# A change to a kernel

A Trainium2 kernel in raw Bass. Each change is traced through the code before it is run; then its result is given, and at the end why.

## The inputs

From the reference program:

~~~python
D_MODEL = 1024
BATCH = 1
SEQ = 1024
DEPTH = 1
CHUNK = 64
D_MIX = D_MODEL
SB_HEADS = 8
SB_HEAD_DIM = 64
D_SB = SB_HEADS * SB_HEAD_DIM
CONV_GROUPS = 8
D_CONV = D_MIX - D_SB
CONV_WIDTH = 3
Q_BLOCK = 128
D_IN_PROJ = 3 * D_SB + 3 * D_CONV
PEER_HEADS = 8
N_KEYS = 128
N_EXPERTS = N_KEYS * N_KEYS
D_KEY = 256
D_HALF = D_KEY // 2
TOPK_HALF = 16
TOPK = 16
TOKEN_BLOCK = 128
EPS = 1e-6
kernel_name = "hymba_stickbreak_shortconv_peer_block"
_drawn_inputs = setup_inputs
def setup_inputs(seed: int = 0) -> dict:
    key = jax.random.key(seed)
    ks = jax.random.split(key, 16)
    f32 = jnp.float32
    def gain(k, n):
        return (1.0 + 0.02 * jax.random.normal(k, (DEPTH, n))).astype(f32)
    return {
        "x": jax.random.normal(ks[0], (BATCH, SEQ, D_MODEL), f32),
        "norm1_g": gain(ks[1], D_MODEL),
        "w_in": jax.random.normal(ks[2], (DEPTH, D_MODEL, D_IN_PROJ), f32) * D_MODEL ** -0.5,
        "q_norm_g": gain(ks[3], SB_HEAD_DIM),
        "k_norm_g": gain(ks[4], SB_HEAD_DIM),
        "conv_w": jax.random.normal(ks[5], (DEPTH, CONV_WIDTH, D_CONV), f32) * CONV_WIDTH ** -0.5,
        "sb_out_g": gain(ks[6], D_SB),
        "conv_out_g": gain(ks[7], D_CONV),
        "w_out": jax.random.normal(ks[8], (DEPTH, D_MIX, D_MODEL), f32) * D_MIX ** -0.5,
        "norm2_g": gain(ks[9], D_MODEL),
        "peer_w_q": jax.random.normal(ks[10], (DEPTH, D_MODEL, PEER_HEADS * D_KEY), f32) * D_MODEL ** -0.5,
        "peer_sub_keys": jax.random.normal(ks[11], (DEPTH, 2, N_KEYS, D_HALF), f32) * D_HALF ** -0.5,
        "peer_u": jax.random.normal(ks[12], (DEPTH, N_EXPERTS, D_MODEL), f32) * D_MODEL ** -0.5,
        "peer_v": jax.random.normal(ks[13], (DEPTH, N_EXPERTS, D_MODEL), f32) * 0.5,
    }
def setup_inputs(seed=0):
    import zlib
    import numpy as np
    out = dict(_drawn_inputs(seed))
    spreads = {}
    factors = {'q_norm_g': 11.161,
     'k_norm_g': 15.521,
     'conv_out_g': 2.81,
     'sb_out_g': 5.178,
     'norm2_g': 3.55}
    for name, (base, spread) in spreads.items():
        noise = np.random.default_rng([zlib.crc32(name.encode()), seed]).standard_normal(out[name].shape)
        drawn = base * np.exp(spread * noise) if base else spread * noise
        out[name] = __import__('jax').numpy.asarray(drawn.astype(out[name].dtype))
    for name, factor in factors.items():
        out[name] = (out[name] * factor).astype(out[name].dtype)
    return out
~~~

## The kernel

This version passes the check below. Parts that the changes do not touch are left out, as marked.

~~~python
from contextlib import ExitStack
import concourse.bass as bass
from concourse import mybir
F32 = mybir.dt.float32
BF16 = mybir.dt.bfloat16
U32 = mybir.dt.uint32
I32 = mybir.dt.int32
ALU = mybir.AluOpType
ACT = mybir.ActivationFunctionType
AX_X = mybir.AxisListType.X
P = 128
D = 1024
S = 1024
BLOCKS = S // P
KD = D // P
HEADS = 8
DH = 64
DSB = HEADS * DH
CH = DSB // P
SCALE = DH ** -0.5
PH = 8
TOPK = 16
NKEYS = 128
PICKS = PH * TOPK
GROUP = 4
GROUPS = PICKS // GROUP
U_SLOTS = 8
V_SLOTS = 16
W_SLOTS = 4
PIECES = 48
PIECE_Q, PIECE_K, PIECE_V, PIECE_XC, PIECE_C, PIECE_B, PIECE_OUT, PIECE_PEER = 0, 4, 8, 12, 16, 20, 24, 32
EPS = 1e-6
# ... lines 33 to 40 stand in the diff
        def sb(name, shape, dt=F32):
            return ctx.enter_context(nc.sbuf_tensor(name, shape, dt))
        def ps(name, shape):
            return ctx.enter_context(nc.psum_tensor(name, shape, F32))
        def sem(name):
            return ctx.enter_context(nc.semaphore(name))
# ... lines 47 to 49 left out
        kT = sb("kT", [P, CH, S])
        vals_sb = sb("vals_sb", [P, BLOCKS, DSB])
        x_next = sb("x_next", [P, D])
        x_mix = sb("x_mix", [P, D])
        h_next = sb("h_next", [P, D])
        h_mix = sb("h_mix", [P, D])
        hT = sb("hT", [P, KD, P])
        g2_all = sb("g2_all", [P, D])
        ra = sb("ra", [P, S + 1])
        rb = sb("rb", [P, S])
        rc = sb("rc", [P, S])
        rd = sb("rd", [P, S])
        band = sb("band", [P, S + 7 * P], BF16)
        qT = sb("qT", [P, CH, P])
        uT = sb("uT", [P, CH, P + 2])
        cvT = sb("cvT", [P, CH, P])
        sbT = sb("sbT", [P, CH, P])
        diag = sb("diag", [P, 2, GROUP, P])
        keysT = sb("keysT", [P, 2 * NKEYS])
        ident = sb("ident", [P, P])
        ones = sb("ones", [P, 1])
        chan_sb = sb("chan_sb", [P, C_END])
        iota_i = sb("iota_i", [P, TOPK], I32)
        iota_f = sb("iota_f", [P, TOPK])
        top_v = sb("top_v", [P, 2 * PH, TOPK])
        top_i = sb("top_i", [P, 2 * PH, TOPK], U32)
        sum_v = sb("sum_v", [P, PH, TOPK])
        sum_p = sb("sum_p", [P, PH, TOPK], U32)
        top_f = rd[:, 0:256].rearrange("p (c k) -> p c k", c=2 * PH)
        pos = rd[:, 256:512].bitcast(U32).rearrange("p (i k) -> p i k", i=2)
        pos_f = rd[:, 512:768].rearrange("p (i k) -> p i k", i=2)
        sel = rd[:, 768:1024].rearrange("p (i k) -> p i k", i=2)
        gate_e = sb("gate_e", [P, PH, TOPK])
# ... lines 83 to 89 left out
        ss = sb("ss", [P, 2 * HEADS])
        rs_a = sb("rs_a", [P, 2 * HEADS])
        rs_t = sb("rs_t", [P, 2 * HEADS])
        inv1 = sb("inv1", [P, 1])
        invqk = sb("invqk", [P, 2 * HEADS])
        ss2 = sb("ss2", [P, 2])
        inv2 = sb("inv2", [P, 2])
        invh = sb("invh", [P, 1])
# ... lines 98 to 101 left out
        pz = ps("pz", [P, S])
        pt = ps("pt", [P, 1024])
        pm = ps("pm", [P, 1024])
        po = pm[:, 512:1024]
        consts_in = sem("consts_in")
# ... lines 107 to 112 stand in the diff
        h_ready = sem("h_ready")
        h_turned = sem("h_turned")
        hT_ready = sem("hT_ready")
        qk_sq = sem("qk_sq")
        qk_norm = sem("qk_norm")
        v_kept = sem("v_kept")
# ... lines 119 to 124 stand in the diff
        cv_ss = sem("cv_ss")
        cv_ss_kept = sem("cv_ss_kept")
        z_psum = sem("z_psum")
        z_masked = sem("z_masked")
        beta_ready = sem("beta_ready")
        a_ready = sem("a_ready")
        a_turned = sem("a_turned")
        aT_ready = sem("aT_ready")
        av_done = sem("av_done")
        sb_kept = sem("sb_kept")
        sb_turned = sem("sb_turned")
        sbT_ready = sem("sbT_ready")
        h2_ready = sem("h2_ready")
        h2_turned = sem("h2_turned")
        h2T_ready = sem("h2T_ready")
        pq_ready = sem("pq_ready")
        s_psum = sem("s_psum")
        s_ready = sem("s_ready")
        s_ranked = sem("s_ranked")
        gate_arg = sem("gate_arg")
# ... lines 145 to 149 left out
        x_mix_set = sem("x_mix_set")
# ... lines 151 to 162 left out
        def wait(eng, s, value):
            if not (isinstance(value, int) and value <= 0):
                eng.wait_ge(s, value)
        def apart(eng):
            eng.sem_inc(passed, 1)
        def grid(ap, n):
            return ap.rearrange("p (a b) -> p a b", a=n)
        def spread(ap, n):
            return ap.unsqueeze(2).to_broadcast([ap.shape[0], ap.shape[1], n])
        block = ctx.enter_context(nc.Block())
        @block.sync
        def _(sp):
            sp.dma_start(chan_sb[:], chan).then_inc(consts_in, 16)
# ... lines 176 to 184 stand in the diff
                sp.wait_ge(acc_free, b + 2)
                sp.dma_start(out[bass.ds(b * P, P), :], x_mix[:]).then_inc(y_out, 16)
                sp.wait_ge(y_out, 16 * (b + 1))
                sp.sem_inc(x_mix_free, 1)
            sp.sem_inc(x_mix_free, 1)
# ... lines 190 to 194 left out
            sp.wait_ge(y_out, 16 * BLOCKS)
        @block.gpsimd
        def _(pool):
            nc.gpsimd.memset(ident[:], 0.0).then_inc(consts_set, 1)
            nc.gpsimd.memset(band[:], 0.0).then_inc(consts_set, 1)
            nc.gpsimd.iota(iota_i[:], [[1, TOPK]], base=0, channel_multiplier=0).then_inc(iota_set, 1)
            nc.gpsimd.memset(ones[:], 1.0).then_inc(consts_set, 1)
# ... lines 202 to 213 left out
            def two_rounds(b, m):
                for r in range(2):
                    first = m * 2 * V_SLOTS + r * V_SLOTS
                    nc.gpsimd.tensor_copy(idx_now[:, r, :], idx_mix[:, bass.ds(first, V_SLOTS)]).then_inc(idx_slice, 1)
                    pool.wait_ge(idx_slice, (b * (PICKS // V_SLOTS)) + 2 * m + r + 1)
                    apart(pool)
                    for g in range(V_SLOTS // GROUP):
                        n = b * GROUPS + (2 * m + r) * (V_SLOTS // GROUP) + g
                        wait(pool, dots_done, n + 1 - U_SLOTS // GROUP)
# ... lines 223 to 228 left out
                        wait(pool, group_done, n + 1 - V_SLOTS // GROUP)
# ... lines 230 to 243 left out
                    two_rounds(b, m)
        @block.tensor
        def _(pe):
# ... lines 247 to 360 stand in the diff
                    pe.wait_ge(acc_free, b + 1)
                for j in range(GROUP):
                    k = n * GROUP + j
                    pe.wait_ge(v_in[k % V_SLOTS], 16 * (b * (PICKS // V_SLOTS) + k // V_SLOTS + 1))
                    for half in range(2):
                        mm = nc.tensor.matmul(acc[:, half * 512:(half + 1) * 512], diag[:, n % 2, j, :],
                                              v_ring[:, k % V_SLOTS, half * 512:(half + 1) * 512],
                                              start=(k == 0), stop=(k == PICKS - 1))
# ... lines 369 to 446 stand in the diff
                act.wait_ge(wgt_ready, b * GROUPS + n + 1)
                if n == 0:
                    act.wait_ge(acc_free, b + 1)
                else:
                    wait(act, group_done, b * GROUPS + n - 1)
                for j in range(GROUP):
                    a = nc.scalar.activation(diag[:, n % 2, j, :], ident[:], copy, scale=wgt[:, n % 2, j:j + 1])
                a.then_inc(diag_ready, 1)
            def gelu(b, n):
                act.wait_ge(dots_done, b * GROUPS + n + 1)
                nc.scalar.activation(acts[:, n % 2, :], dots[:, n % 2, :], ACT.Gelu).then_inc(gelu_done, 1)
            def take(b):
                act.wait_ge(picks_ready, b + 1)
                nc.scalar.activation(h_mix[:], h_next[:], copy).then_inc(h_mix_set, 1)
                nc.scalar.activation(gate_mix[:], gate_next[:].rearrange("p h k -> p (h k)"),
                                     copy).then_inc(h_mix_set, 1)
            def take_residual(b):
                act.wait_ge(x_mix_free, b + 1)
# ... lines 465 to 489 stand in the diff
        def _(dve):
            V = nc.vector
            count = {"here": 0, "front": 0}
            def step(ins):
                ins.then_inc(own_v, 1)
                count["here"] += 1
            def settle(b):
                dve.wait_ge(own_v, b * count["front"] + count["here"])
            def inverse_root(b, o, sums, n, scale, done=None):
                a, t = rs_a[:, 0:n], rs_t[:, 0:n]
                step(V.tensor_scalar(a, sums, scale, EPS, ALU.mult, ALU.add))
                settle(b)
                step(V.tensor_scalar(o.bitcast(I32), a.bitcast(I32), 1, None, ALU.logical_shift_right))
                settle(b)
                step(V.tensor_scalar(o.bitcast(I32), o.bitcast(I32), -1.0, MAGIC, ALU.mult, ALU.add))
                settle(b)
                for i in range(4):
                    step(V.tensor_tensor(t, o, o, ALU.mult))
                    settle(b)
                    step(V.scalar_tensor_tensor(t, t, -0.5, a, ALU.mult, ALU.mult))
                    settle(b)
                    last = V.scalar_tensor_tensor(o, t, 1.5, o, ALU.add, ALU.mult)
                    if i == 3 and done is not None:
                        last.then_inc(done, 1)
                    else:
                        step(last)
# ... lines 516 to 535 stand in the diff
                apart(dve)
                row = lambda r, c: r[:, o + c * NKEYS:o + (c + 1) * NKEYS]
                for c in range(4):
                    step(V.max(top_v[:, 4 * q + c, 0:8], row(rb, c)))
# ... lines 540 to 547 left out
                for c in range(4):
                    step(V.max(top_v[:, 4 * q + c, 8:16], row(rc, c)))
                settle(b)
                apart(dve)
                for c in range(4):
                    i = V.max_index(top_i[:, 4 * q + c, 8:16], top_v[:, 4 * q + c, 8:16], row(rc, c))
                i.then_inc(s_ranked, 1)
            def combine(b, q):
                if q == 0:
                    dve.wait_ge(s_ranked, 4 * (b + 1))
                h0 = 4 * q
                first = top_v[:, 2 * h0:2 * h0 + 8:2, :].unsqueeze(3).to_broadcast([P, 4, TOPK, TOPK])
                second = top_v[:, 2 * h0 + 1:2 * h0 + 8:2, :].unsqueeze(2).to_broadcast([P, 4, TOPK, TOPK])
                step(V.tensor_tensor(rc[:].rearrange("p (h i j) -> p h i j", h=4, i=TOPK), first, second, ALU.add))
                settle(b)
                apart(dve)
# ... lines 564 to 574 left out
                for c in range(4):
                    step(V.max(sum_v[:, h0 + c, 8:16], row(ra, c)))
                settle(b)
                apart(dve)
# ... lines 579 to 619 stand in the diff
                    inverse_root(b, invqk[:], ss[:], 2 * HEADS, 1.0 / DH)
                    for i in range(2):
                        V.tensor_tensor(grid(rb[:, i * 512:(i + 1) * 512], HEADS),
# ... lines 623 to 639 stand in the diff
                        settle(b)
                        for c in range(CH):
# ... lines 642 to 690 stand in the diff
                    step(V.reciprocal(rden[:], den[:]))
                    settle(b)
                    wait(dve, h_mix_set, 2 * b)
                    step(V.tensor_tensor(gate_next[:], gate_e[:], spread(rden[:], TOPK), ALU.mult))
                    wait(dve, idx_taken, b)
                    V.scalar_tensor_tensor(idx_next[:], sel[:, 0, :], float(NKEYS), sel[:, 1, :], ALU.mult,
                                           ALU.add).then_inc(picks_ready, 1)
            def weights(b, n):
                dve.wait_ge(gelu_done, b * GROUPS + n + 1)
                V.tensor_tensor(wgt[:, n % 2, :], acts[:, n % 2, :], gate_mix[:, n * GROUP:(n + 1) * GROUP],
                                ALU.mult).then_inc(wgt_ready, 1)
            def dot(b, n):
                for j in range(GROUP):
                    k = n * GROUP + j
                    dve.wait_ge(u_in[k % U_SLOTS], 16 * (b * (PICKS // U_SLOTS) + k // U_SLOTS + 1))
                    u = u_ring[:, k % U_SLOTS, :]
                    d = V.tensor_tensor_reduce(u, u, h_mix[:], 1.0, 0.0, ALU.mult, ALU.add,
                                               dots[:, n % 2, j:j + 1])
                d.then_inc(dots_done, 1)
            def finish(b):
                dve.wait_ge(group_done, (b + 1) * GROUPS)
                dve.wait_ge(x_mix_set, b + 1)
                V.tensor_tensor(x_mix[:], acc[:], x_mix[:], ALU.add).then_inc(acc_free, 1)
# ... lines 714 to 719 left out
            step(V.tensor_copy(iota_f[:], iota_i[:]))
            settle(0)
# ... lines 722 to 739 stand in the diff
            for n in range(GROUPS):
                if n >= 1:
                    weights(BLOCKS - 1, n - 1)
# ... lines 743 to 781 left out
~~~

## The check

Each version is built for the chip and then run in the instruction-level simulator with its race detector on. The run must end, and the outputs must be finite and agree with the reference within bounds. A version can fail by a data race, a semaphore race, a deadlock, NaN or inf, wrong values, a read of memory that it has not written, or a refusal by the build. The simulator fills memory that was never written with NaN and refuses most reads of bytes that still belong to an earlier tile.

## Change 1, to the kernel above

~~~diff
--- before.py
+++ after.py
@@ -33,8 +33,22 @@
 MASKED = -1e30
 TAKEN = -3e38
 MAGIC = float(0x5F3759DF)
-FRONT_AT = 2
-SLICES = 30
+S_NORM1 = 0
+S_PROJ = 2
+S_QK = 5
+S_HEAD = 7
+S_CONV = 6
+S_SB = 16
+S_OUT = 17
+S_NORM2 = 20
+S_PEER = 21
+S_RANK = 24
+S_JOIN = 27
+S_LAST = 29
+PIECES_AT = {S_PROJ: (0, 3), S_PROJ + 1: (3, 6), S_PROJ + 2: (6, 9), S_PROJ + 3: (9, 12),
+             **{S_CONV + i: (12 + 2 * i, 14 + 2 * i) for i in range(6)},
+             S_OUT: (24, 27), S_OUT + 1: (27, 30), S_OUT + 2: (30, 32),
+             S_PEER: (32, 35), S_PEER + 1: (35, 38), S_PEER + 2: (38, 41), S_PEER + 3: (41, 44), S_PEER + 4: (44, 48)}
 C_G1, C_CONV, C_GCV, C_GSB, C_GQ, C_GK, C_END = 0, 8, 20, 24, 28, 29, 30
 def build(nc, x, wstream, chan, keys, norm2_g, peer_u, peer_v, out):
     with ExitStack() as ctx:
@@ -107,6 +121,7 @@
         consts_set = sem("consts_set")
         iota_set = sem("iota_set")
         x_in = sem("x_in")
+        residual_in = sem("residual_in")
         w_in = [sem(f"w_in{i}") for i in range(W_SLOTS)]
         piece_done = sem("piece_done")
         norm1 = sem("norm1")
@@ -119,6 +134,7 @@
         qk_turned = sem("qk_turned")
         qkT_ready = sem("qkT_ready")
         xc_kept = sem("xc_kept")
+        u_ready = sem("u_ready")
         cv_raw = sem("cv_raw")
         cv_sq = sem("cv_sq")
         cvT_ready = sem("cvT_ready")
@@ -176,9 +192,12 @@
             sp.dma_start(keysT[:], keys).then_inc(consts_in, 16)
             sp.dma_start(g2_all[:], norm2_g.to_broadcast([P, D])).then_inc(consts_in, 16)
             def loads(b):
-                wait(sp, x_mix_set, b)
-                sp.dma_start(x_next[:], x[bass.ds(b * P, P), :]).then_inc(x_in, 16)
+                wait(sp, s_ranked, 4 * b)
+                sp.dma_start(rb[:], x[bass.ds(b * P, P), :]).then_inc(x_in, 16)
                 for j in range(PIECES):
+                    if j == PIECE_OUT - W_SLOTS:
+                        wait(sp, x_mix_set, b)
+                        sp.dma_start(x_next[:], x[bass.ds(b * P, P), :]).then_inc(residual_in, 16)
                     wait(sp, piece_done, b * PIECES + j - W_SLOTS + 1)
                     sp.dma_start(w_ring[:, j % W_SLOTS, :], wstream[j]).then_inc(w_in[j % W_SLOTS], 16)
             def store(b):
@@ -247,114 +266,108 @@
             def piece(b, j):
                 pe.wait_ge(w_in[j % W_SLOTS], 16 * (b * (PIECES // W_SLOTS) + j // W_SLOTS + 1))
                 return w_ring[:, j % W_SLOTS, :]
-            def rows(b, first, o, o2=None):
-                for j in range(4):
-                    w = piece(b, first + j)
-                    for i in range(2):
-                        k = 2 * j + i
-                        mm = nc.tensor.matmul(o, hT[:, k, :], w[:, i * 512:(i + 1) * 512],
-                                              start=(k == 0), stop=(k == KD - 1))
-                    mm.then_inc(piece_done, 1)
-            def columns(b, first, o):
-                for c in range(4):
-                    w = piece(b, first + c)
-                    for k in range(KD):
-                        mm = nc.tensor.matmul(o[:, c * P:(c + 1) * P], w[:, k * P:(k + 1) * P], hT[:, k, :],
-                                              start=(k == 0), stop=(k == KD - 1))
-                    mm.then_inc(piece_done, 1)
+            def product(b, j):
+                w = piece(b, j)
+                if j < PIECE_XC:
+                    o = (pm[:, 0:512], pm[:, 512:1024], pz[:, 0:512])[j // 4]
+                    terms = [(o, hT[:, k, :], w[:, (k % 2) * 512:(k % 2 + 1) * 512], k == 0, k == KD - 1)
+                             for k in (2 * (j % 4), 2 * (j % 4) + 1)]
+                elif PIECE_OUT <= j < PIECE_PEER:
+                    o, half = (pm, pz)[(j - PIECE_OUT) // 4], (j % 4) // 2
+                    src = (sbT, cvT)[half]
+                    terms = [(o[:, half * 512:(half + 1) * 512], src[:, c, :],
+                              w[:, (c % 2) * 512:(c % 2 + 1) * 512], c == 0, c == CH - 1)
+                             for c in (2 * (j % 2), 2 * (j % 2) + 1)]
+                else:
+                    q = (j - PIECE_PEER) // 4
+                    bank = 0 if j < PIECE_OUT else (q % 2) * 512
+                    o = pm[:, bank + (j % 4) * P:bank + (j % 4 + 1) * P]
+                    terms = [(o, w[:, k * P:(k + 1) * P], hT[:, k, :], k == 0, k == KD - 1) for k in range(KD)]
+                for o, left, right, start, stop in terms:
+                    mm = nc.tensor.matmul(o, left, right, start=start, stop=stop)
+                mm.then_inc(piece_done, 1)
             def turn(dst, src, tiles):
                 for t in range(tiles):
                     mm = nc.tensor.transpose(dst[:, t * P:(t + 1) * P], src[:, t * P:(t + 1) * P], ident[:])
                 return mm
-            def attend(b, i):
-                if i >= 2:
-                    h = i - 2
-                    pe.wait_ge(aT_ready, b * HEADS + h + 1)
-                    for t in range(BLOCKS):
-                        mm = nc.tensor.matmul(po[:, h * DH:(h + 1) * DH], rd[:, t * P:(t + 1) * P],
-                                              vals_sb[:, t, h * DH:(h + 1) * DH],
-                                              start=(t == 0), stop=(t == BLOCKS - 1))
-                    mm.then_inc(av_done, 1)
-                if i < HEADS:
-                    if i == 0:
-                        pe.wait_ge(v_kept, b + 1)
-                        pe.wait_ge(cv_raw, b + 1)
-                        pe.wait_ge(qkT_ready, 2 * b + 2)
-                    wait(pe, z_masked, b * HEADS + i)
-                    r = DH * (i % 2)
-                    for half in range(2):
-                        mm = nc.tensor.matmul(pz[:, half * 512:(half + 1) * 512], qT[r:r + DH, i // 2, :],
-                                              kT[r:r + DH, i // 2, half * 512:(half + 1) * 512],
-                                              start=True, stop=True)
-                    mm.then_inc(z_psum, 1)
-                if 1 <= i <= HEADS:
-                    pe.wait_ge(a_ready, b * HEADS + i)
-                    wait(pe, aT_ready, b * HEADS + i - 1)
+            def scores(b, i):
+                if i == 0:
+                    pe.wait_ge(v_kept, b + 1)
+                    pe.wait_ge(qkT_ready, 2 * b + 2)
+                wait(pe, z_masked, b * HEADS + i)
+                r = DH * (i % 2)
+                for half in range(2):
+                    mm = nc.tensor.matmul(pz[:, half * 512:(half + 1) * 512], qT[r:r + DH, i // 2, :],
+                                          kT[r:r + DH, i // 2, half * 512:(half + 1) * 512],
+                                          start=True, stop=True)
+                mm.then_inc(z_psum, 1)
+            def values(b, h):
+                pe.wait_ge(aT_ready, b * HEADS + h + 1)
+                for t in range(BLOCKS):
+                    mm = nc.tensor.matmul(po[:, h * DH:(h + 1) * DH], rd[:, t * P:(t + 1) * P],
+                                          vals_sb[:, t, h * DH:(h + 1) * DH],
+                                          start=(t == 0), stop=(t == BLOCKS - 1))
+                mm.then_inc(av_done, 1)
+            def peer_scores(b, q):
+                pe.wait_ge(pq_ready, 4 * b + q + 1)
+                if q >= 2:
+                    pe.wait_ge(s_ready, 4 * b + q - 1)
+                o = (q % 2) * 512
+                for c in range(4):
+                    mm = nc.tensor.matmul(pz[:, o + c * P:o + (c + 1) * P], rd[:, o + c * P:o + (c + 1) * P],
+                                          keysT[:, (c % 2) * NKEYS:(c % 2 + 1) * NKEYS],
+                                          start=True, stop=True)
+                mm.then_inc(s_psum, 1)
+            def early(b, t):
+                if t == S_QK + 1:
+                    pe.wait_ge(qk_norm, 2 * b + 2)
+                    turn(pt, rb, 8).then_inc(qk_turned, 1)
+                if S_HEAD < t <= S_HEAD + HEADS:
+                    h = t - S_HEAD - 1
+                    pe.wait_ge(a_ready, b * HEADS + h + 1)
+                    if h >= 1:
+                        pe.wait_ge(aT_ready, b * HEADS + h)
                     turn(pt, rb, BLOCKS).then_inc(a_turned, 1)
-            def front(b, s):
-                if s == 0:
+            def late(b, t):
+                if t == S_NORM1 + 1:
                     pe.wait_ge(h_ready, b + 1)
                     wait(pe, h2T_ready, b)
                     turn(pt, ra, KD).then_inc(h_turned, 1)
-                if s == 1:
+                if S_HEAD < t <= S_HEAD + HEADS:
+                    values(b, t - S_HEAD - 1)
+                if S_HEAD - 1 <= t < S_HEAD - 1 + HEADS:
+                    scores(b, t - S_HEAD + 1)
+                if t == S_CONV + 6:
+                    pe.wait_ge(cv_sq, b + 1)
+                    for c in range(CH):
+                        mm = nc.tensor.matmul(pm[:, 0:1], h_next[:, 512 + c * P:512 + (c + 1) * P], ones[:],
+                                              start=(c == 0), stop=(c == CH - 1))
+                    mm.then_inc(cv_ss, 1)
+                if t == S_SB:
+                    pe.wait_ge(sb_kept, b + 1)
+                    turn(pt, rd, CH).then_inc(sb_turned, 1)
+                if t == S_NORM2:
+                    pe.wait_ge(h2_ready, b + 1)
+                    turn(pt, h_next, KD).then_inc(h2_turned, 1)
+                if t == S_PROJ:
                     pe.wait_ge(hT_ready, b + 1)
                     wait(pe, s_ready, b * 4)
-                    rows(b, PIECE_Q, pm[:, 0:512])
-                    rows(b, PIECE_K, pm[:, 512:1024])
-                if s == 2:
-                    rows(b, PIECE_V, pz[:, 0:512])
-                if s == 3:
-                    pe.wait_ge(qk_norm, 2 * b + 2)
-                    turn(pt, rb, 8).then_inc(qk_turned, 1)
-                    columns(b, PIECE_XC, pm[:, 0:512])
-                    columns(b, PIECE_C, pm[:, 512:1024])
-                if s == 4:
-                    columns(b, PIECE_B, pz[:, 512:1024])
-                if s == 5:
-                    pe.wait_ge(cv_sq, b + 1)
-                    for c in range(CH):
-                        mm = nc.tensor.matmul(pm[:, 0:1], rc[:, 512 + c * P:512 + (c + 1) * P], ones[:],
-                                              start=(c == 0), stop=(c == CH - 1))
-                    mm.then_inc(cv_ss, 1)
-                if 5 <= s < 5 + HEADS + 2:
-                    attend(b, s - 5)
-                if s == 16:
-                    pe.wait_ge(sb_kept, b + 1)
-                    turn(pt, rd, CH).then_inc(sb_turned, 1)
-                if s == 17:
+                if t == S_CONV + 2:
+                    pe.wait_ge(xc_kept, b + 1)
+                if t == S_CONV + 4:
+                    pe.wait_ge(u_ready, b + 1)
+                if t == S_OUT:
                     pe.wait_ge(sbT_ready, b + 1)
                     pe.wait_ge(cvT_ready, b + 1)
                     pe.wait_ge(cv_ss_kept, b + 1)
-                    for n, o in enumerate((pm, pz)):
-                        for j in range(4):
-                            w = piece(b, PIECE_OUT + 4 * n + j)
-                            src, bank = (sbT, o[:, 0:512]) if j < 2 else (cvT, o[:, 512:1024])
-                            for i in range(2):
-                                c = (2 * j + i) % CH
-                                mm = nc.tensor.matmul(bank, src[:, c, :], w[:, i * 512:(i + 1) * 512],
-                                                      start=(c == 0), stop=(c == CH - 1))
-                            mm.then_inc(piece_done, 1)
-                if s == 19:
-                    pe.wait_ge(h2_ready, b + 1)
-                    turn(pt, h_next, KD).then_inc(h2_turned, 1)
-                if 20 <= s < 24:
-                    q = s - 20
-                    if q == 0:
-                        pe.wait_ge(h2T_ready, b + 1)
-                    if q >= 2:
-                        pe.wait_ge(pq_ready, 4 * b + q - 1)
-                    columns(b, PIECE_PEER + 4 * q, pm[:, (q % 2) * 512:(q % 2) * 512 + 512])
-                if 21 <= s < 25:
-                    q = s - 21
-                    pe.wait_ge(pq_ready, 4 * b + q + 1)
-                    if q >= 2:
-                        pe.wait_ge(s_ready, 4 * b + q - 1)
-                    o = (q % 2) * 512
-                    for c in range(4):
-                        mm = nc.tensor.matmul(pz[:, o + c * P:o + (c + 1) * P], rd[:, o + c * P:o + (c + 1) * P],
-                                              keysT[:, (c % 2) * NKEYS:(c % 2 + 1) * NKEYS],
-                                              start=True, stop=True)
-                    mm.then_inc(s_psum, 1)
+                if t == S_PEER:
+                    pe.wait_ge(h2T_ready, b + 1)
+                for j in range(*PIECES_AT.get(t, (0, 0))):
+                    if j in (PIECE_PEER + 8, PIECE_PEER + 12):
+                        pe.wait_ge(pq_ready, 4 * b + (j - PIECE_PEER) // 4 - 1)
+                    product(b, j)
+                if S_PEER + 2 <= t < S_PEER + 6:
+                    peer_scores(b, t - S_PEER - 2)
             def mix(b, n):
                 pe.wait_ge(diag_ready, b * GROUPS + n + 1)
                 if n == 0:
@@ -369,78 +382,76 @@
                 mm.then_inc(group_done, 1)
             pe.wait_ge(consts_in, 48)
             pe.wait_ge(consts_set, 5)
-            for s in range(SLICES):
-                front(0, s)
+            for t in range(S_LAST + 1):
+                early(0, t)
+                late(0, t)
             with pe.Fori(1, BLOCKS) as b:
-                for n in range(GROUPS):
-                    if n >= 1:
-                        mix(b - 1, n - 1)
-                    if n >= FRONT_AT:
-                        front(b, n - FRONT_AT)
+                for t in range(GROUPS):
+                    early(b, t)
+                    if t >= 1:
+                        mix(b - 1, t - 1)
+                    late(b, t)
                 mix(b - 1, GROUPS - 1)
             for n in range(GROUPS):
                 mix(BLOCKS - 1, n)
         @block.scalar
         def _(act):
             copy = ACT.Copy
-            def front(b, s):
-                if s == 0:
+            def front(b, t):
+                if t == S_NORM1 + 1:
                     act.wait_ge(norm1, b + 1)
-                    nc.scalar.activation(ra[:, 0:D], x_next[:], copy, scale=inv1[:]).then_inc(h_ready, 1)
-                if s == 1:
+                    nc.scalar.activation(ra[:, 0:D], rb[:], copy, scale=inv1[:]).then_inc(h_ready, 1)
+                if t == S_QK:
+                    act.wait_ge(piece_done, b * PIECES + PIECE_K + 4)
                     for i in range(2):
-                        act.wait_ge(piece_done, b * PIECES + PIECE_Q + 4 * (i + 1))
                         nc.scalar.activation(rc[:, i * 512:(i + 1) * 512], pm[:, i * 512:(i + 1) * 512],
                                              ACT.Square).then_inc(qk_sq, 1)
-                if s == 2:
-                    act.wait_ge(piece_done, b * PIECES + PIECE_V + 4)
-                    nc.scalar.activation(vals_sb[:, bass.ds(b, 1), :], pz[:, 0:512].unsqueeze(1),
-                                         copy).then_inc(v_kept, 1)
-                if s == 3:
+                if t == S_QK + 1:
                     act.wait_ge(qk_turned, b + 1)
                     nc.scalar.activation(qT[:], grid(pt[:, 0:512], CH), copy,
                                          scale=chan_sb[:, C_GQ:C_GQ + 1]).then_inc(qkT_ready, 1)
                     nc.scalar.activation(kT[:, :, bass.ds(b * P, P)], grid(pt[:, 512:1024], CH), copy,
                                          scale=chan_sb[:, C_GK:C_GK + 1]).then_inc(qkT_ready, 1)
+                    act.wait_ge(piece_done, b * PIECES + PIECE_V + 4)
+                    nc.scalar.activation(vals_sb[:, bass.ds(b, 1), :], pz[:, 0:512].unsqueeze(1),
+                                         copy).then_inc(v_kept, 1)
+                if t == S_CONV + 2:
                     act.wait_ge(piece_done, b * PIECES + PIECE_XC + 4)
-                    nc.scalar.activation(rc[:, 0:512], pm[:, 0:512], copy).then_inc(xc_kept, 1)
-                if s == 4:
+                    nc.scalar.activation(h_next[:, 0:512], pm[:, 0:512], copy).then_inc(xc_kept, 1)
+                if t == S_CONV + 6:
                     act.wait_ge(cv_raw, b + 1)
-                    nc.scalar.activation(rc[:, 512:1024], rc[:, 0:512], ACT.Square).then_inc(cv_sq, 1)
-                if 5 <= s < 5 + HEADS + 1:
-                    i = s - 5
-                    if i >= 1:
-                        act.wait_ge(a_turned, b * HEADS + i)
-                        wait(act, av_done, b * HEADS + i - 1)
-                        if i == 1:
-                            wait(act, s_psum, 4 * b)
-                        nc.scalar.activation(rd[:], pt[:], copy).then_inc(aT_ready, 1)
-                    if i < HEADS:
-                        act.wait_ge(z_masked, b * HEADS + i + 1)
-                        if i == 0:
-                            act.wait_ge(cv_ss, b + 1)
-                            act.wait_ge(cvT_ready, b + 1)
-                        nc.scalar.activation(rb[:], ra[:, 0:S], ACT.Sigmoid, scale=SCALE)
-                        nc.scalar.activation(rc[:], ra[:, 0:S], ACT.Sigmoid, scale=-SCALE).then_inc(beta_ready, 1)
-                if s == 15:
+                    nc.scalar.activation(h_next[:, 512:1024], h_next[:, 0:512], ACT.Square).then_inc(cv_sq, 1)
+                if S_HEAD < t <= S_HEAD + HEADS:
+                    h = t - S_HEAD - 1
+                    act.wait_ge(a_turned, b * HEADS + h + 1)
+                    wait(act, av_done, b * HEADS + h)
+                    if h == 0:
+                        wait(act, s_psum, 4 * b)
+                    nc.scalar.activation(rd[:], pt[:], copy).then_inc(aT_ready, 1)
+                if S_HEAD <= t < S_HEAD + HEADS:
+                    i = t - S_HEAD
+                    act.wait_ge(z_masked, b * HEADS + i + 1)
+                    nc.scalar.activation(rb[:], ra[:, 0:S], ACT.Sigmoid, scale=SCALE)
+                    nc.scalar.activation(rc[:], ra[:, 0:S], ACT.Sigmoid, scale=-SCALE).then_inc(beta_ready, 1)
+                if t == S_SB:
                     act.wait_ge(av_done, (b + 1) * HEADS)
                     nc.scalar.activation(rd[:, 0:512], po, copy).then_inc(sb_kept, 1)
-                if s == 19:
+                if t == S_NORM2 + 1:
                     act.wait_ge(h2_turned, b + 1)
                     nc.scalar.activation(hT[:], grid(pt[:], KD), copy).then_inc(h2T_ready, 1)
-                if 21 <= s < 25:
-                    q, o = s - 21, ((s - 21) % 2) * 512
+                if S_RANK <= t < S_RANK + 4:
+                    q, o = t - S_RANK, ((t - S_RANK) % 2) * 512
                     act.wait_ge(s_psum, 4 * b + q + 1)
                     if q >= 2:
                         act.wait_ge(s_ranked, 4 * b + q - 1)
                     nc.scalar.activation(rb[:, o:o + 512], pz[:, o:o + 512], copy).then_inc(s_ready, 1)
-                if 20 <= s < 24:
-                    q, o = s - 20, ((s - 20) % 2) * 512
+                if S_PEER + 2 <= t < S_PEER + 6:
+                    q, o = t - S_PEER - 2, ((t - S_PEER - 2) % 2) * 512
                     act.wait_ge(piece_done, b * PIECES + PIECE_PEER + 4 * (q + 1))
                     if q == 0:
                         act.wait_ge(sb_turned, b + 1)
                     nc.scalar.activation(rd[:, o:o + 512], pm[:, o:o + 512], copy).then_inc(pq_ready, 1)
-                if s == 28:
+                if t == S_LAST:
                     act.wait_ge(gate_arg, b + 1)
                     nc.scalar.activation(gate_e[:], gate_e[:], ACT.Exp).then_inc(gate_exp, 1)
             def diagonals(b, n):
@@ -465,25 +476,24 @@
                 nc.scalar.activation(x_mix[:], x_next[:], copy).then_inc(x_mix_set, 1)
             act.wait_ge(consts_in, 48)
             act.wait_ge(consts_set, 5)
-            for s in range(SLICES):
-                front(0, s)
+            for t in range(S_LAST + 1):
+                front(0, t)
             with act.Fori(1, BLOCKS) as b:
                 take(b - 1)
-                for n in range(GROUPS):
-                    if n >= 1:
-                        diagonals(b - 1, n - 1)
-                    gelu(b - 1, n)
-                    if n == FRONT_AT - 1:
+                for t in range(GROUPS):
+                    if t >= 1:
+                        diagonals(b - 1, t - 1)
+                    front(b, t)
+                    gelu(b - 1, t)
+                    if t == 1:
                         take_residual(b - 1)
-                    if n >= FRONT_AT:
-                        front(b, n - FRONT_AT)
                 diagonals(b - 1, GROUPS - 1)
             take(BLOCKS - 1)
             for n in range(GROUPS):
                 if n >= 1:
                     diagonals(BLOCKS - 1, n - 1)
                 gelu(BLOCKS - 1, n)
-                if n == FRONT_AT - 1:
+                if n == 1:
                     take_residual(BLOCKS - 1)
             diagonals(BLOCKS - 1, GROUPS - 1)
         @block.vector
@@ -516,20 +526,19 @@
                         settle(b)
             def square_sum(b, src, junk, o):
                 step(V.tensor_tensor_reduce(junk, src, src, 1.0, 0.0, ALU.mult, ALU.add, o))
-            def attend(b, i):
-                if 1 <= i <= HEADS:
-                    dve.wait_ge(beta_ready, b * HEADS + i)
-                    step(V.tensor_tensor_scan(ra[:, 0:S][:, ::-1], rc[:, ::-1], rc[:, ::-1], 1.0,
-                                              ALU.mult, ALU.bypass))
-                    settle(b)
-                    V.tensor_tensor(rb[:], rb[:], ra[:, 1:S + 1], ALU.mult).then_inc(a_ready, 1)
-                if i < HEADS:
-                    dve.wait_ge(z_psum, b * HEADS + i + 1)
-                    if 1 <= i:
-                        dve.wait_ge(a_ready, b * HEADS + i)
-                    apart(dve)
-                    V.tensor_tensor(ra[:, 0:S], pz[:], band[:, bass.ds((BLOCKS - 1 - b) * P, S)],
-                                    ALU.add).then_inc(z_masked, 1)
+            def mask(b, i):
+                dve.wait_ge(z_psum, b * HEADS + i + 1)
+                if i >= 1:
+                    dve.wait_ge(a_ready, b * HEADS + i)
+                apart(dve)
+                V.tensor_tensor(ra[:, 0:S], pz[:], band[:, bass.ds((BLOCKS - 1 - b) * P, S)],
+                                ALU.add).then_inc(z_masked, 1)
+            def stick(b, i):
+                dve.wait_ge(beta_ready, b * HEADS + i + 1)
+                step(V.tensor_tensor_scan(ra[:, 0:S][:, ::-1], rc[:, ::-1], rc[:, ::-1], 1.0,
+                                          ALU.mult, ALU.bypass))
+                settle(b)
+                V.tensor_tensor(rb[:], rb[:], ra[:, 1:S + 1], ALU.mult).then_inc(a_ready, 1)
             def rank(b, q):
                 dve.wait_ge(s_ready, 4 * b + q + 1)
                 o = (q % 2) * 512
@@ -579,41 +588,87 @@
                 for c in range(4):
                     step(V.max_index(sum_p[:, h0 + c, 8:16], sum_v[:, h0 + c, 8:16], row(ra, c)))
                 settle(b)
-            def look_up(b):
-                flat = sum_p[:].rearrange("p h k -> p (h k)")
-                step(V.tensor_scalar(pos[:, 0, :], flat, 4, None, ALU.logical_shift_right))
-                step(V.tensor_scalar(pos[:, 1, :], flat, 15, None, ALU.bitwise_and))
-                step(V.tensor_copy(top_f[:], top_i[:]))
-                settle(b)
-                step(V.tensor_copy(pos_f[:], pos[:]))
-                settle(b)
-                for q in range(2):
-                    k0 = q * 64
-                    for half, r in ((0, ra), (1, rc)):
-                        hot = r[:, 0:1024].rearrange("p (k a) -> p k a", a=TOPK)
-                        step(V.tensor_tensor(hot, iota_f[:].unsqueeze(1).to_broadcast([P, 64, TOPK]),
-                                             spread(pos_f[:, half, k0:k0 + 64], TOPK), ALU.is_equal))
-                    settle(b)
-                    for half, r in ((0, ra), (1, rc)):
-                        hot = r[:, 0:1024].rearrange("p (h k a) -> p h k a", h=4, a=TOPK)
-                        step(V.tensor_tensor(hot, hot, top_f[:, 8 * q + half:8 * q + 8:2, :].unsqueeze(2)
-                                             .to_broadcast([P, 4, TOPK, TOPK]), ALU.mult))
-                    settle(b)
-                    for half, r in ((0, ra), (1, rc)):
-                        hot = r[:, 0:1024].rearrange("p (k a) -> p k a", a=TOPK)
-                        step(V.tensor_reduce(sel[:, half, k0:k0 + 64], hot, AX_X, ALU.add))
-                    settle(b)
-            def front(b, s):
-                if s == 0:
+            def look_up(b, q):
+                if q == 0:
+                    flat = sum_p[:].rearrange("p h k -> p (h k)")
+                    step(V.tensor_scalar(pos[:, 0, :], flat, 4, None, ALU.logical_shift_right))
+                    step(V.tensor_scalar(pos[:, 1, :], flat, 15, None, ALU.bitwise_and))
+                    step(V.tensor_copy(top_f[:], top_i[:]))
+                    settle(b)
+                    step(V.tensor_copy(pos_f[:], pos[:]))
+                    settle(b)
+                k0 = q * 64
+                for half, r in ((0, ra), (1, rc)):
+                    hot = r[:, 0:1024].rearrange("p (k a) -> p k a", a=TOPK)
+                    step(V.tensor_tensor(hot, iota_f[:].unsqueeze(1).to_broadcast([P, 64, TOPK]),
+                                         spread(pos_f[:, half, k0:k0 + 64], TOPK), ALU.is_equal))
+                settle(b)
+                for half, r in ((0, ra), (1, rc)):
+                    hot = r[:, 0:1024].rearrange("p (h k a) -> p h k a", h=4, a=TOPK)
+                    step(V.tensor_tensor(hot, hot, top_f[:, 8 * q + half:8 * q + 8:2, :].unsqueeze(2)
+                                         .to_broadcast([P, 4, TOPK, TOPK]), ALU.mult))
+                settle(b)
+                for half, r in ((0, ra), (1, rc)):
+                    hot = r[:, 0:1024].rearrange("p (k a) -> p k a", a=TOPK)
+                    step(V.tensor_reduce(sel[:, half, k0:k0 + 64], hot, AX_X, ALU.add))
+                settle(b)
+            def early(b, t):
+                if t == S_NORM1:
                     dve.wait_ge(x_in, 16 * (b + 1))
-                    square_sum(b, x_next[:], ra[:, 0:D], ss[:, 0:1])
+                    square_sum(b, rb[:], ra[:, 0:D], ss[:, 0:1])
                     settle(b)
                     inverse_root(b, inv1[:], ss[:, 0:1], 1, 1.0 / D, done=norm1)
-                if s == 1:
+                if t == S_PROJ:
                     dve.wait_ge(h_turned, b + 1)
                     V.tensor_tensor(hT[:], grid(pt[:], KD), spread(chan_sb[:, C_G1:C_G1 + KD], P),
                                     ALU.mult).then_inc(hT_ready, 1)
-                if s == 2:
+                if S_HEAD <= t < S_HEAD + HEADS:
+                    mask(b, t - S_HEAD)
+                if t == S_CONV + 4:
+                    step(V.tensor_copy(uT[:, :, 0:2], uT[:, :, P:P + 2]))
+                    settle(b)
+                    dve.wait_ge(xc_kept, b + 1)
+                    dve.wait_ge(piece_done, b * PIECES + PIECE_C + 4)
+                    V.tensor_tensor(uT[:, :, 2:P + 2], grid(pm[:, 0:512], CH), grid(h_next[:, 0:512], CH),
+                                    ALU.mult).then_inc(u_ready, 1)
+                if t == S_CONV + 6:
+                    dve.wait_ge(piece_done, b * PIECES + PIECE_B + 4)
+                    V.tensor_tensor(grid(h_next[:, 0:512], CH), grid(pm[:, 0:512], CH),
+                                    grid(h_next[:, 512:1024], CH), ALU.mult).then_inc(cv_raw, 1)
+                    dve.wait_ge(cv_raw, b + 1)
+                    V.tensor_tensor(cvT[:], grid(h_next[:, 0:512], CH), spread(chan_sb[:, C_GCV:C_GCV + CH], P),
+                                    ALU.mult).then_inc(cvT_ready, 1)
+                if t == S_CONV + 7:
+                    dve.wait_ge(cv_ss, b + 1)
+                    V.tensor_copy(ss2[:, 1:2], pm[:, 0:1]).then_inc(cv_ss_kept, 1)
+                if t == S_OUT:
+                    dve.wait_ge(sb_turned, b + 1)
+                    V.tensor_tensor(sbT[:], grid(pt[:, 0:512], CH), spread(chan_sb[:, C_GSB:C_GSB + CH], P),
+                                    ALU.mult).then_inc(sbT_ready, 1)
+                if t == S_NORM2:
+                    dve.wait_ge(residual_in, 16 * (b + 1))
+                    for i in range(2):
+                        for n, o in enumerate((pm, pz)):
+                            if i == 0:
+                                dve.wait_ge(piece_done, b * PIECES + PIECE_OUT + 4 * (n + 1))
+                            xs = x_next[:, n * 512:(n + 1) * 512]
+                            step(V.scalar_tensor_tensor(xs, o[:, i * 512:(i + 1) * 512], inv2[:, i:i + 1], xs,
+                                                        ALU.mult, ALU.add))
+                        settle(b)
+                    square_sum(b, x_next[:], ra[:, 0:D], ss[:, 0:1])
+                    settle(b)
+                    inverse_root(b, invh[:], ss[:, 0:1], 1, 1.0 / D)
+                    V.scalar_tensor_tensor(h_next[:], x_next[:], invh[:], g2_all[:], ALU.mult,
+                                           ALU.mult).then_inc(h2_ready, 1)
+                if t in (S_JOIN, S_JOIN + 1):
+                    combine(b, t - S_JOIN)
+                if t == S_JOIN + 1:
+                    V.tensor_tensor(gate_e[:], sum_v[:], sum_v[:, :, 0:1].to_broadcast([P, PH, TOPK]),
+                                    ALU.subtract).then_inc(gate_arg, 1)
+                if t == S_LAST:
+                    look_up(b, 1)
+            def late(b, t):
+                if t == S_QK:
                     dve.wait_ge(qk_sq, 2 * (b + 1))
                     step(V.tensor_reduce(ss[:], grid(rc[:], 2 * HEADS), AX_X, ALU.add))
                     settle(b)
@@ -623,17 +678,12 @@
                                         grid(pm[:, i * 512:(i + 1) * 512], HEADS),
                                         spread(invqk[:, i * HEADS:(i + 1) * HEADS], DH),
                                         ALU.mult).then_inc(qk_norm, 1)
-                if s == 3:
-                    step(V.tensor_copy(uT[:, :, 0:2], uT[:, :, P:P + 2]))
-                    settle(b)
-                    dve.wait_ge(xc_kept, b + 1)
-                    dve.wait_ge(piece_done, b * PIECES + PIECE_C + 4)
-                    step(V.tensor_tensor(uT[:, :, 2:P + 2], grid(pm[:, 512:1024], CH), grid(rc[:, 0:512], CH),
-                                         ALU.mult))
-                if s == 4:
-                    y = grid(rc[:, 512:1024], CH)
+                if S_HEAD <= t < S_HEAD + HEADS:
+                    stick(b, t - S_HEAD)
+                if t == S_CONV + 4:
+                    y = grid(h_next[:, 512:1024], CH)
                     tap = lambda w, c: chan_sb[:, C_CONV + w * CH + c:C_CONV + w * CH + c + 1]
-                    settle(b)
+                    dve.wait_ge(u_ready, b + 1)
                     for c in range(CH):
                         step(V.tensor_scalar(y[:, c, :], uT[:, c, 0:P], tap(0, c), None, ALU.mult))
                     for w in (1, 2):
@@ -642,49 +692,16 @@
                             step(V.scalar_tensor_tensor(y[:, c, :], uT[:, c, w:w + P], tap(w, c), y[:, c, :],
                                                         ALU.mult, ALU.add))
                     settle(b)
-                    dve.wait_ge(piece_done, b * PIECES + PIECE_B + 4)
-                    V.tensor_tensor(grid(rc[:, 0:512], CH), grid(pz[:, 512:1024], CH), y,
-                                    ALU.mult).then_inc(cv_raw, 1)
-                    dve.wait_ge(cv_raw, b + 1)
-                    V.tensor_tensor(cvT[:], grid(rc[:, 0:512], CH), spread(chan_sb[:, C_GCV:C_GCV + CH], P),
-                                    ALU.mult).then_inc(cvT_ready, 1)
-                if s == 5:
-                    dve.wait_ge(cv_ss, b + 1)
-                    V.tensor_copy(ss2[:, 1:2], pm[:, 0:1]).then_inc(cv_ss_kept, 1)
-                if 5 <= s < 5 + HEADS + 1:
-                    attend(b, s - 5)
-                if s == 15:
+                if t == S_SB:
                     dve.wait_ge(sb_kept, b + 1)
                     square_sum(b, rd[:, 0:512], rb[:, 0:512], ss2[:, 0:1])
                     settle(b)
                     inverse_root(b, inv2[:], ss2[:], 2, 1.0 / DSB)
-                if s == 16:
-                    dve.wait_ge(sb_turned, b + 1)
-                    V.tensor_tensor(sbT[:], grid(pt[:, 0:512], CH), spread(chan_sb[:, C_GSB:C_GSB + CH], P),
-                                    ALU.mult).then_inc(sbT_ready, 1)
-                if s == 18:
-                    for n, o in enumerate((pm, pz)):
-                        dve.wait_ge(piece_done, b * PIECES + PIECE_OUT + 4 * (n + 1))
-                        xs = x_next[:, n * 512:(n + 1) * 512]
-                        step(V.scalar_tensor_tensor(xs, o[:, 0:512], inv2[:, 0:1], xs, ALU.mult, ALU.add))
-                        settle(b)
-                        step(V.scalar_tensor_tensor(xs, o[:, 512:1024], inv2[:, 1:2], xs, ALU.mult, ALU.add))
-                    settle(b)
-                    square_sum(b, x_next[:], ra[:, 0:D], ss[:, 0:1])
-                    settle(b)
-                    inverse_root(b, invh[:], ss[:, 0:1], 1, 1.0 / D)
-                    V.scalar_tensor_tensor(h_next[:], x_next[:], invh[:], g2_all[:], ALU.mult,
-                                           ALU.mult).then_inc(h2_ready, 1)
-                if 22 <= s < 26:
-                    rank(b, s - 22)
-                if s in (26, 27):
-                    combine(b, s - 26)
-                if s == 27:
-                    V.tensor_tensor(gate_e[:], sum_v[:], sum_v[:, :, 0:1].to_broadcast([P, PH, TOPK]),
-                                    ALU.subtract).then_inc(gate_arg, 1)
-                if s == 28:
-                    look_up(b)
-                if s == 29:
+                if S_RANK <= t < S_RANK + 4:
+                    rank(b, t - S_RANK)
+                if t == S_JOIN + 1:
+                    look_up(b, 0)
+                if t == S_LAST:
                     dve.wait_ge(gate_exp, b + 1)
                     step(V.tensor_reduce(den[:], gate_e[:], AX_X, ALU.add))
                     settle(b)
@@ -722,18 +739,19 @@
             set_up = count["here"]
             dve.wait_ge(consts_in, 48)
             dve.wait_ge(consts_set, 5)
-            for s in range(SLICES):
-                front(0, s)
+            for t in range(S_LAST + 1):
+                early(0, t)
+                late(0, t)
             count["front"] = count["here"] - set_up
             with dve.Fori(1, BLOCKS) as b:
                 count["here"] = set_up
                 dve.wait_ge(h_mix_set, 2 * b)
-                for n in range(GROUPS):
-                    if n >= 1:
-                        weights(b - 1, n - 1)
-                    dot(b - 1, n)
-                    if n >= FRONT_AT:
-                        front(b, n - FRONT_AT)
+                for t in range(GROUPS):
+                    if t >= 1:
+                        weights(b - 1, t - 1)
+                    early(b, t)
+                    dot(b - 1, t)
+                    late(b, t)
                 weights(b - 1, GROUPS - 1)
                 finish(b - 1)
             dve.wait_ge(h_mix_set, 2 * BLOCKS)
~~~

### Trace

1. The hunks in diff order.
 - Constants: `FRONT_AT` and `SLICES` go. Slot numbers (`S_NORM1` = 0 to `S_LAST` = 29) and the `PIECES_AT` table come in.
 - New semaphores `residual_in` and `u_ready`.
 - SP `loads`: x now goes to `rb` behind `s_ranked`. `x_next` is loaded at piece 20 behind `x_mix_set`, incrementing `residual_in`.
 - PE: `product(b, j)` replaces `rows`, `columns` and the output loop. XC, C and B all use `pm[:, 0:512]`. The work splits into `early` and `late` around `mix`.
 - ACT: the first normalisation reads `rb`, and the conv copy and square use `h_next`. Slots are renumbered and `front` runs before `gelu`.
 - DVE: `attend` becomes `mask` and `stick`, `look_up` is split by q, and `front` becomes `early` and `late` around `dot`. Conv reads `pm` and `h_next`.
 - Driver loops on three engines call the new functions.

2. Do the pieces cover 0 to 47 once and in order? Slots 2-5 give 0-11, slots 6-11 give 12-23, slots 17-19 give 24-31, and slots 21-25 give 32-47. That makes 48 pieces, each incrementing `piece_done` once. `product` for j = 24 gives `pm`, half 0, `sbT`, c 0 and 1. For j = 30 it gives `pz`, half 1, `cvT`, c 0 and 1. For j = 44, q = 3 and the bank offset is 512. For these three the operands match the removed loops.

3. Is `rb` free for the x DMA? For b = 1 it waits `s_ranked >= 4`, and every read of `rb` in `rank` shown is a settled step before that increment. DVE reads `rb` at slot 0 after `x_in`, and ACT reads it at slot 1 after `norm1`. DVE overwrites it at late slot 5, after it waited on `h_turned`, which follows `h_ready`. The buffer is ordered.

4. Is `x_next` loaded over a live residual? `wait(sp, x_mix_set, b)` stands before the DMA, and ACT raises it after copying `x_next`. Block 0 has no earlier reader. DVE waits `residual_in >= 16*(b+1)` at slot 20, so the data has landed.

5. Does `h_next` survive its new conv use? ACT writes [0:512] at slot 8, after its own `take(b-1)` and after `gelu` waits on dots that DVE issued behind `h_mix_set >= 2*b`. DVE writes `y` in [512:1024] at late slot 10. `cv_raw` at slot 12 reads it, and ACT squares over it only after `cv_raw`. PE reads the squares after `cv_sq`, and DVE waits `cv_ss` at slot 13 before `h_next` is rewritten at slot 20. No gap appears.

6. Is `pm` bank 0 reused safely? Q is read until `qk_norm`, and PE waits for that at early slot 6 before piece 12. XC is read until `xc_kept` (PE waits at slot 8 before piece 16). C is read until `u_ready` (PE waits at slot 10 before piece 20). B is read until `cv_raw`, and the `cv_ss` matmul follows through `cv_sq`. `po` is the other bank. The Trainium skill's PSUM page puts collisions per bank and quadrant, and these accesses are separated either by bank or by a wait.

7. Head pipeline, first trip: scores(0) at PE late 6, mask(0) at DVE early 7, both sigmoids at ACT 7, stick(0) at DVE late 7, transpose at PE early 8, `rd` copy at ACT 8, values(0) at PE late 8. Middle: scores(4) at PE 10, mask(4) at DVE early 11, stick(4) at DVE late 11. Last: scores(7) at PE 13, mask(7) and stick(7) at DVE 14, values(7) at PE 15. Each wait is met by an earlier position or by an independent engine.

8. Peer pipeline, b = 0: piece 40 at PE slot 23 waits `pq_ready >= 1`, given by ACT 23 after `piece_done >= 36`, which PE reached at slot 22. peer_scores(0) at PE 23 gives `s_psum` 1, and ACT 24 gives `s_ready` 1. At ACT 26, q = 2 waits `s_ranked >= 1`, from rank(0). At ACT 27, q = 3 waits `s_ranked >= 2`, from rank(1), then gives `s_ready` 4. These waits close.

9. DVE order for ranking and joining, with b = 0. `late` has `if S_RANK <= t < S_RANK + 4: rank(b, t - S_RANK)`, so rank(0) to rank(3) run in late slots 24, 25, 26 and 27. `early` has `if t in (S_JOIN, S_JOIN + 1): combine(b, t - S_JOIN)` with `S_JOIN = 27`, so combine(0, 0) runs in early slot 27.

10. Does combine(0, 0) need rank(3)? Its first lines are `if q == 0: dve.wait_ge(s_ranked, 4 * (b + 1))`, a wait for 4. The increment is `i.then_inc(s_ranked, 1)`, once per `rank`. The prologue is `for t in range(S_LAST + 1): early(0, t); late(0, t)`. On reaching early slot 27, DVE has issued ranks 0, 1 and 2, so `s_ranked` is at most 3. The fourth increment belongs to rank(0, 3) in late slot 27, behind this wait in the same DVE stream.

11. Could something else supply the fourth increment? In the printed code `s_ranked` is only waited on by ACT and SP, and only `rank` increments it. In the old `front`, ranks were at s 22 to 25 and combine at 26, so the wait found 4. Here slot 27 holds both, with the consumer in the earlier half. The Trainium skill's overview gives each engine its own instruction stream and program counter. DVE cannot pass its own wait to reach rank(3).

12. The rest of the kernel then stops. `gate_arg` and `picks_ready` never rise, ACT stays at slot 29 in the prologue, and no output row is written. SP's x load for block 1 also stops at `s_ranked >= 4`. This does not depend on timing, since the missing increment stands behind the wait in the same DVE stream; it occurs in block 0.

13. Remaining places: settle counts stay consistent because `early` and `late` are traced in the same order in the prologue and the loop. `u_ready` replaces one step and is waited on directly. `look_up` halves follow `pos_f` in order. No earlier race or invalid operand was found. The forecast is a hang, with DVE waiting on an increment queued behind its own wait, certain on every schedule.

Verdict before the run: it deadlocks (chance of passing: 2 in 100).

### Result

The version deadlocked.

~~~text
DeadlockException: Deadlock detected!
simulate(): machine quiescent with 7 timeline(s) still parked — deadlock:
  Core 0: DVE waits for an instruction of its own.
  The program has branches, so an instruction said to be still to come may never run.
  Core 0: DVE is stuck at I-4522 (TensorTensor, kernel.py:570): s_ranked (Sem142) is 3 and must be >= 4. DVE I-4579 (MaxIndex, kernel.py:562) would add 1, but comes 48 instructions after this wait, on the same engine; 4 more instructions would add to it.
  Core 0: PL is stuck at I-396 (EventSemaphore, just before kernel.py:230): picks_ready (Sem145) is 0 and must be >= 1. DVE I-4641 (TensorScalarPtr, kernel.py:713) would add 1, but comes 95 instructions after I-4522, where DVE is stuck; 1 more instruction would add to it.
  Core 0: ACT is stuck at I-3443 (Activation, kernel.py:456): gate_arg (Sem143) is 0 and must be >= 1. DVE I-4610 (TensorTensor, kernel.py:666) would add 1, but comes 74 instructions after I-4522, where DVE is stuck; 1 more instruction would add to it.
  Core 0: SP is stuck at I-6171 (FusedRegOps, just before kernel.py:196): s_ranked (Sem142) is 3 and must be >= 4. DVE I-4579 (MaxIndex, kernel.py:562) would add 1, but comes 48 instructions after I-4522, where DVE is stuck; 4 more instructions would add to it.
  Core 0: PE is stuck at I-1780 (EventSemaphore, just before kernel.py:379): diag_ready (Sem177) is 0 and must be >= 1. ACT I-3465 (Activation, kernel.py:464) would add 1, but comes 14 instructions after I-3443, where ACT is stuck; 63 more instructions would add to it.
~~~

## Trying a fix

Steps 9 to 11 found it: DVE stands at I-4522 with `s_ranked` 3 of 4, and rank(0, 3) in late slot 27 holds I-4579. Moving `S_JOIN` to 28 puts combine(0, 0) behind it; `S_LAST` must follow to 30, so that look_up(b, 1) stays behind look_up(b, 0).

~~~diff
--- before.py
+++ after.py
@@ -44,6 +44,6 @@
 S_PEER = 21
 S_RANK = 24
-S_JOIN = 27
-S_LAST = 29
+S_JOIN = 28
+S_LAST = 30
 PIECES_AT = {S_PROJ: (0, 3), S_PROJ + 1: (3, 6), S_PROJ + 2: (6, 9), S_PROJ + 3: (9, 12),
              **{S_CONV + i: (12 + 2 * i, 14 + 2 * i) for i in range(6)},
~~~

Ranks fill late slots 24 to 27, so the wait in early slot 28 finds 4. Joins take 28 and 29, and the exponential and second lookup take 30, within the 32 loop slots 0 to 31. The prologue follows `S_LAST`, and the step counts stay equal. The remaining risk is a later fault that the deadlock hid, chiefly in the steady loop or in the left-out SP and Pool lines; the printed waits close in every slot. Chance of passing: 88 in 100.

The patched version passed the check.

The pass confirms that the moved slots close the wait and shows no second fault behind it; the patched version was not run on a chip. It cures the fault. `combine(b, 0)` loses its place ahead of `dot(b - 1, 27)`, and the last lookup and gate work end one slot later. The demand for 4 stays. `combine(b, 0)` reads only rows 0 to 7 of `top_v`, from ranks 0 and 1, but it writes all of `rc`, which the last `max_index` of rank(b, 3) reads and which only `s_ranked` counts, so in the patched order the demand is not spare.

## Why change 1 failed

The deciding rule is that an engine cannot pass its own wait: a count that it must see and that it alone raises has to be raised earlier in its stream. It rests on the message and on one instruction stream per engine. Before the change ranks stood at s 22 to 25 and combines at 26 and 27. A chip would hang too (not run); the Trainium skill's page on debugging hangs lists unsatisfiable waits as a cause.

The trace in hindsight. The forecast was right, by the real cause. Steps 9 and 10 decided it. Step 11 has one false clause: "`s_ranked` is only waited on by ACT and SP". DVE's `combine` waits on it too, as step 10 quotes; three engines wait. Its other half, that only `rank` increments it, holds for the printed code. Step 12's stalls of ACT and SP match the message. Step 3 rested partly on left-out lines of `rank`. The patched version passes with two slot numbers changed, so the simulator raises nothing against the `rb`, `x_next`, `h_next` and `pm` reuse that steps 3 to 6 closed; that settles nothing for a chip.

To carry over. When work is moved within an engine's stream, for instance when slots are split into an early and a late half, compare, for every wait on a semaphore that only the same engine increments, the value demanded with the total of the increments that stand before it in that engine's stream.
